# A change to a kernel

A Trainium2 kernel in raw Bass. Each change is traced through the code before it is run; then its result is given, and at the end why.

## The inputs

From the reference program:

~~~python
D_MODEL = 2048
BATCH = 1
SEQ = 256
DEPTH = 1
CHUNK = 64
N_MEM = 256
MIX_WIDTH = D_MODEL
W_A = MIX_WIDTH // 2
G_A = 8
GA_DIM = W_A // G_A
SGU_BLOCK = 128
W_B = MIX_WIDTH - W_A
H_B = 8
DH_B = W_B // H_B
Q_BLOCK = 128
X_HEADS = 4
X_DH = D_MODEL // X_HEADS
D_FF = 5632
EPS = 1e-6
kernel_name = "hybrid_sgu_stickbreak_macaron_block"
_drawn_inputs = setup_inputs
def setup_inputs(seed: int = 0) -> dict:
    key = jax.random.key(seed)
    ks = jax.random.split(key, 32)
    f32 = jnp.float32
    def w(k, shape, fan_in):
        return jax.random.normal(k, shape, f32) * (fan_in ** -0.5)
    def gain(k, shape):
        return 1.0 + 0.05 * jax.random.normal(k, shape, f32)
    L = DEPTH
    return {
        "x": jax.random.normal(ks[0], (BATCH, SEQ, D_MODEL), f32),
        "mem": jax.random.normal(ks[1], (BATCH, N_MEM, D_MODEL), f32),
        "ffn1_norm": gain(ks[2], (L, D_MODEL)),
        "ffn1_w_in": w(ks[3], (L, D_MODEL, 2 * D_FF), D_MODEL),
        "ffn1_w_out": w(ks[4], (L, D_FF, D_MODEL), D_FF),
        "mix_norm": gain(ks[5], (L, D_MODEL)),
        "w_mix_in": w(ks[6], (L, D_MODEL, 2 * W_A + 3 * W_B), D_MODEL),
        "ln_v_gain": gain(ks[7], (L, W_A)),
        "ln_v_bias": 0.02 * jax.random.normal(ks[8], (L, W_A), f32),
        "spatial_w": w(ks[9], (L, G_A, SGU_BLOCK, SGU_BLOCK), SGU_BLOCK),
        "spatial_b": 1.0 + 0.1 * jax.random.normal(ks[10], (L, G_A, SGU_BLOCK), f32),
        "gnorm_a": gain(ks[11], (L, W_A)),
        "gnorm_b": gain(ks[12], (L, W_B)),
        "w_mix_out": w(ks[13], (L, MIX_WIDTH, D_MODEL), MIX_WIDTH),
        "cross_norm": gain(ks[14], (L, D_MODEL)),
        "mem_norm": gain(ks[15], (L, D_MODEL)),
        "w_cq": w(ks[16], (L, D_MODEL, D_MODEL), D_MODEL),
        "w_ckv": w(ks[17], (L, D_MODEL, 2 * D_MODEL), D_MODEL),
        "w_co": w(ks[18], (L, D_MODEL, D_MODEL), D_MODEL),
        "ffn2_norm": gain(ks[19], (L, D_MODEL)),
        "ffn2_w_in": w(ks[20], (L, D_MODEL, 2 * D_FF), D_MODEL),
        "ffn2_w_out": w(ks[21], (L, D_FF, D_MODEL), D_FF),
        "final_norm": gain(ks[22], (D_MODEL,)),
    }
def setup_inputs(seed=0):
    import zlib
    import numpy as np
    out = dict(_drawn_inputs(seed))
    spreads = {}
    factors = {'ln_v_gain': 3.582,
     'ln_v_bias': 8.0,
     'cross_norm': 8.0,
     'mem_norm': 8.0,
     'ffn2_norm': 4.025}
    for name, (base, spread) in spreads.items():
        noise = np.random.default_rng([zlib.crc32(name.encode()), seed]).standard_normal(out[name].shape)
        drawn = base * np.exp(spread * noise) if base else spread * noise
        out[name] = __import__('jax').numpy.asarray(drawn.astype(out[name].dtype))
    for name, factor in factors.items():
        out[name] = (out[name] * factor).astype(out[name].dtype)
    return out
~~~

## The kernel

This version passes the check below. Parts that the changes do not touch are left out, as marked.

~~~python
from contextlib import ExitStack
import concourse.bass as bass
from concourse import mybir
from concourse.alu_op_type import AluOpType as ALU
P = 128
D = 2048
TOK = 256
FF = 5632
W_GROUP = 1024
HEADS_B = 8
EPS = 1e-6
CH = 512
NT = TOK // P
UK = 2
RING = 4
DC = D // CH
KT = D // P
U8 = KT // UK
FKT = FF // P
U22 = FKT // UK
WARM = 8
FJ = FF // CH
OUT_SCALE = float(D) ** -0.5
PAIR = 2 * U8
FAST = 2
def pair_order():
    plain = [(0, u) for u in range(FAST, U8)] + [(1, u) for u in range(FAST, U8)]
    order = []
    for s in range(FAST):
        order += [("fast", s), ("fast", s)] + plain[:2]
        plain = plain[2:]
    return order + plain
PAIR_ORDER = pair_order()
FAST_AT = [PAIR_ORDER.index(("fast", s)) for s in range(FAST)]
FAST_END = FAST_AT[-1] + 2
# ... lines 36 to 42 stand in the diff
CKV = MIX_IN + 10 * U8
MIX_OUT = CKV + 2 * DC * U8
CQ = MIX_OUT + DC * U8
CO = CQ + DC * U8
FFN2_IN = CO + DC * U8
FFN2_OUT = FFN2_IN + 2 * FJ * U8
UNITS = FFN2_OUT + DC * U22
MIX_COLS = [1024, 1536, 0, 512, 2048, 3072, 2560, 3584, 4096, 4608]
CKV_COLS = [D + CH * c for c in range(DC)] + [CH * c for c in range(DC)]
FILLS = [("x", U8), ("hid1", FJ), ("h1", DC), ("ya0", 1), ("ya1", 1), ("yb0", 1), ("yb1", 1),
         ("h2", DC)] + [(f"cq{k}", 1) for k in range(DC)] + [("h3", DC), ("hid2", FJ)]
PE_FILLS = [("h2", 1)]
TURNS = [("hid1", FJ), ("h1", DC), ("qk", 4), ("ya0", 1), ("ya1", 1), ("ck0", 1), ("yb0", 1),
         ("ck1", 1), ("yb1", 1), ("ck2", 1), ("ck3", 1), ("h2", DC - 1)] + [(f"cq{k}", 1) for k in range(DC)] + [
         ("h3", DC), ("hid2", FJ)]
AUX = ["sgu0", "sgu1"]
for _j in range(4):
    AUX += [f"z{_j}", f"cum{_j}", f"av{_j}"]
AUX += ["s0", "pt0", "o0", "s1", "pt1", "o1", "s2", "pt2", "o2", "s3", "pt3", "o3"]
STATS = ["x", "h1", "ln0", "ln1", "mem", "ya", "yb", "h2", "h3", "out0", "out1"]
SQUARES = [("x", DC), ("h1", DC), ("mem", DC), ("ya", 2), ("yb", 2), ("h2", DC), ("h3", DC),
           ("out", DC - 1)]
GAIN_ROWS = [("mix_norm", 16), ("gnorm_a", 8), ("gnorm_b", 8), ("cross_norm", 16), ("mem_norm", 16),
             ("ffn2_norm", 16), ("spatial_b", 8), ("ffn1_norm", 16)]
GAIN_AT = {}
for _name, _rows in GAIN_ROWS:
    GAIN_AT[_name] = sum(r for _, r in GAIN_ROWS[:len(GAIN_AT)])
N_GAINS = sum(r for _, r in GAIN_ROWS)
FIRST_GAIN = GAIN_AT["ffn1_norm"]
STAGED = [("qk", 4), ("ck", DC), ("cq", DC)]
# ... lines 73 to 110 left out
def encoder_block(nc, x, x_cols, mem, mem_cols, first_cols, ws_cols, ffn1_w_in, ffn1_w_out, w_mix_in,
# ... lines 112 to 118 left out
    with ctx:
# ... lines 120 to 139 left out
        with ExitStack() as early:
# ... lines 141 to 143 left out
            mix_hi = [sb(f"mix_hi{s}", [P, 3, P], f32r, early) for s in range(FAST)]
# ... lines 145 to 147 left out
        a_hi = sb("a_hi", [P, KT, TOK], f32r)
        a_lo = sb("a_lo", [P, KT, TOK], f32r)
        b_hi = sb("b_hi", [P, KT, TOK], f32r)
        b_lo = sb("b_lo", [P, KT, TOK], f32r)
# ... lines 152 to 154 left out
        stage = sb("stage", [P, NT, CH])
# ... lines 156 to 169 left out
        with ExitStack() as region:
            sb("early_hid_hi", [P, FKT - KT - 4, TOK], f32r, region)
            mix_lo += [sb(f"mix_lo{s}", [P, 3, P], f32r, region) for s in range(1, FAST)]
            sb("gap_hid", [P, 4 * TOK - (FAST - 1) * 3 * P], f32, region)
            sb("early_hid_lo", [P, FKT - KT - 4, TOK], f32r, region)
            shared = sb("shared", [P, NT, CH], f32, region)
# ... lines 176 to 205 left out
        def k_hi(head):
            return a_hi[:, 4 * head:4 * head + 4]
        def v_hi(head):
            return a_lo[:, 4 * head:4 * head + 4].rearrange("p (m b) n -> p m (b n)", m=NT)
# ... lines 210 to 212 left out
        aux = ctx.enter_context(nc.psum_tensor("aux", [P, 2, CH], f32))
# ... lines 214 to 249 left out
        silu_done = sem("silu_done")
# ... lines 251 to 296 left out
        mix_ready = sem("mix_ready")
        mix_hi_done = sem("mix_hi_done")
        mix_lo_done = sem("mix_lo_done")
# ... lines 300 to 313 left out
        dve_self = sem("dve_self")
# ... lines 315 to 318 left out
        silus = {FFN1_IN: 0, FFN2_IN: FJ}
        fast_pairs = {FFN1_IN: 0, FFN2_IN: FJ - 1}
        def fast_count(base, j, s):
            return FAST * fast_pairs[base] - FAST + s + FAST * j
        def fast_done(base):
            return base + PAIR * (FJ - 1) + FAST_END
        def loads_of(base, j, p):
            return 16 * (slot_loads(base, p % RING) + p // RING + rate(p, PAIR) * j) + 16
        @block.sync
        def _(eng):
# ... lines 329 to 373 left out
            def ffn_in(w, base, hid, late=None, last=None):
                if base == FFN1_IN:
# ... lines 376 to 387 left out
                with eng.Fori(1, FJ) as j:
                    for p in range(PAIR):
                        if p == SEND_AT:
                            send(number(TURNS, hid) - 1 + j, stage[:], hid_done, silus[base] + j)
                        if p == SEND_AT + 1:
                            fetch(number(TURNS, hid) - 1 + j, first=base == FFN1_IN)
                        load(w, PAIR * j + p, base + PAIR * j, p)
            def h_again(in_base, q):
                if in_base == FFN1_IN:
# ... lines 397 to 401 left out
            def ffn_out(w, base, hid, in_base, name):
                for u in range(U22):
# ... lines 404 to 407 left out
                    if u == U8:
                        send(number(TURNS, hid, FJ - 1), stage[:], hid_done, silus[in_base] + FJ)
# ... lines 410 to 420 left out
            ffn_in(ffn1_w_in, FFN1_IN, "hid1")
            ffn_out(ffn1_w_out, FFN1_OUT, "hid1", FFN1_IN, "h1")
# ... lines 423 to 459 left out
            ffn_in(ffn2_w_in, FFN2_IN, "hid2", late=from_h("h3", DC - 2), last=from_h("h3", DC - 1))
            ffn_out(ffn2_w_out, FFN2_OUT, "hid2", FFN2_IN, None)
# ... lines 462 to 471 left out
        def _(eng):
            steps = [0]
            def chain(ins):
                steps[0] += 1
                ins.then_inc(pool_self, 1)
                eng.wait_ge(pool_self, steps[0])
            eng.memset(ones[:], 1.0).then_inc(ones_set, 1)
            chain(eng.memset(ident[:], 0.0))
# ... lines 480 to 487 left out
            chain(eng.memset(minus_half[:], -0.5))
# ... lines 489 to 493 left out
            def affine(half):
# ... lines 495 to 501 left out
                chain(last)
# ... lines 503 to 511 left out
            eng.wait_ge(w_used, fast_done(FFN1_IN))
# ... lines 513 to 544 left out
            eng.wait_ge(w_used, fast_done(FFN2_IN))
# ... lines 546 to 554 left out
        def _(eng):
            steps = [0]
            def chain(ins):
                steps[0] += 1
                ins.then_inc(act_self, 1)
                eng.wait_ge(act_self, steps[0])
# ... lines 561 to 575 left out
            def x_hi(u):
                eng.wait_ge(x_t_in[u], 16)
                for k in range(UK * u, UK * u + UK):
                    last = eng.activation(a_hi[:, k], x_t[:, k], ACT.Copy,
# ... lines 580 to 582 left out
            def mem_part_hi(q):
                eng.wait_ge(mem_t_in[q], 16)
                for k in range(4 * q, 4 * q + 4):
                    last = eng.activation(b_hi[:, k], mem_t[:, k], ACT.Copy,
# ... lines 587 to 609 left out
            def mix_parts_hi(base, s, hi, used):
                eng.wait_ge(mix_ready, FAST * (fast_pairs[base] > 0) + s + 1)
# ... lines 612 to 615 left out
            def ffn_in(base, rs, first, hid, first_hi):
                def silu(gate_used):
                    eng.wait_ge(stat_out, stat(rs) + 1)
                    eng.wait_ge(w_used, gate_used)
                    eng.wait_ge(mix_lo_done, FAST * (fast_pairs[base] > 0) + FAST)
# ... lines 621 to 623 left out
                    last.then_inc(silu_done, 1)
                def fast_hi(j, s):
                    p = FAST_AT[s]
                    eng.wait_ge(t1_done, fast_count(base, j, s) + 1)
                    split(base, j, p, PAIR)
# ... lines 629 to 632 left out
                    split(base, j, p + 1, PAIR)
                def pair(j, hid_dst):
                    for s in range(FAST):
                        fast_hi(j, s)
                        split(base, j, FAST_AT[s] + 2, PAIR)
                        if s == FAST - 1:
                            fill_hi(turned, number(TURNS, hid) + j, hid_dst, src=stage4)
                        split(base, j, FAST_AT[s] + 3, PAIR)
                    for p in range(4 * FAST, PAIR - 3):
                        split(base, j, p, PAIR)
                    eng.wait_ge(w_used, base + PAIR * j + FAST_END)
                    eng.activation(copy_p1, sum_p1, ACT.Copy).then_inc(p1_copied, 1)
                    split(base, j, PAIR - 3, PAIR)
                    split(base, j, PAIR - 2, PAIR)
# ... lines 647 to 650 left out
                    last.then_inc(silu_done, 1)
                    split(base, j, PAIR - 1, PAIR)
# ... lines 653 to 670 left out
                                    h_hi[:, bass.ds(4 * n - 4, 4), :], gain - 4 + 4 * n)
            eng.dma_start(arrived[:, FIRST_GAIN:N_GAINS + TOK], first_cols[:, FIRST_GAIN:]
                          ).then_inc(gains_in, 16)
            eng.dma_start(x_t[:, 1], x_cols[:, 1]).then_inc(x_t_in[0], 16)
            eng.wait_ge(ones_set, 1)
            eng.activation(nmax[:, 0:1], ones[:, 0:1], ACT.Copy).then_inc(act_self, 1)
            steps[0] += 1
            def first_pair_of_x(silu):
                for p in range(2 * U8):
                    if p == 0:
                        eng.wait_ge(first_w_in[0], 16)
                        eng.activation(w_hi[:, 0, 0], raw[:, 0, 0], ACT.Copy).then_inc(first_hi, 1)
                        eng.wait_ge(gains_in, 16)
                        eng.wait_ge(x_t_in[0], 16)
                        eng.activation(a_hi[:, 1], x_t[:, 1], ACT.Copy,
                                       scale=gains[:, FIRST_GAIN + 1:FIRST_GAIN + 2]).then_inc(t_hi, 1)
                        eng.wait_ge(w_loaded[0], 16)
                        eng.activation(w_hi[:, 0, 1], raw[:, 0, 1], ACT.Copy).then_inc(w_hi_done, 1)
                        continue
                    if p in X_AT:
                        x_hi(X_AT.index(p))
                    if p < HALVED:
                        eng.wait_ge(first_w_in[p], 16)
                        eng.activation(w_hi[:, p, 0], raw[:, p, 0], ACT.Copy).then_inc(first_hi, 1)
                        eng.wait_ge(w_loaded[p], 16)
                        eng.activation(w_hi[:, p, 1], raw[:, p, 1], ACT.Copy).then_inc(w_hi_done, 1)
                        continue
                    split(FFN1_IN, p // U8, p % U8, wait=p >= RING)
                    if 10 <= p < 10 + DC:
# ... lines 700 to 707 stand in the diff
            eng.wait_ge(other_gains_in, 16)
            ffn_out(FFN1_OUT, "hid1", "h1", a_hi, GAIN_AT["mix_norm"])
            def gelu(c, done):
                eng.wait_ge(w_used, done)
                for t in range(NT):
                    last = eng.activation(uv[:, t, MIX_COLS[c]:MIX_COLS[c] + CH], acc[:, NT * (c % 2) + t],
                                          ACT.Gelu_apprx_tanh, scale=rstd[:, stat("h1"), t:t + 1])
                last.then_inc(gelu_done, 1)
            for c in range(10):
                first = MIX_IN + U8 * c
                for u in range(U8):
                    split(MIX_IN, c, u, after_long=c == 0)
                    if u == 0 and c == 2:
                        eng.wait_ge(stat_out, stat("h1") + 1)
                        gelu(0, MIX_IN + HEAD_END)
                    if u == 1 and 2 <= c <= 5:
                        mem_part_hi(c - 2)
                    if u == 0 and c == 4:
                        eng.wait_ge(ws_done, 1)
                        eng.activation(ws_hi[:], ws_t[:], ACT.Copy).then_inc(ws_hi_done, 1)
                    if u == 4 and 4 <= c <= 5:
                        half = c - 4
                        eng.wait_ge(v_affine, half + 1)
                        if half == 1:
                            eng.wait_ge(aux_full, AUX.index("sgu0") + 1)
                        at = W_GROUP + half * CH
                        eng.activation(gv_hi[:], uv[:, :, at:at + CH], ACT.Copy).then_inc(gv_hi_done, 1)
                    if u == 6 and 5 <= c <= 6:
                        eng.wait_ge(ya_done, c - 4)
# ... lines 737 to 749 left out
                    if u == 2 and c == 1:
                        fill_hi(turned, number(TURNS, "h1", 3) + 1, a_hi[:, 3 * 4:4 * 4],
                                GAIN_AT["mix_norm"] + 3 * 4)
            for c in range(2 * DC):
                first = CKV + U8 * c
                for u in range(U8):
# ... lines 756 to 764 left out
                    if (c, u) in Y_AT:
                        q = Y_AT.index((c, u))
                        fill_hi(turned, number(TURNS, Y_FILLS[q]) + 1, a_hi[:, 4 * q:4 * q + 4], Y_GAINS[q])
# ... lines 768 to 774 left out
                    if u == 5 and c < 4:
                        eng.wait_ge(z_done, c + 1)
                        chain(eng.activation(sp[:], z[:], ACT.Abs))
                        chain(eng.activation(sp[:], sp[:], ACT.Exp, scale=-1.0))
# ... lines 779 to 785 left out
            def turned_h2_hi(n):
                fill_hi(turned, number(TURNS, "h2", n) + 1, b_hi[:, 4 * n:4 * n + 4],
# ... lines 788 to 819 left out
            def head_out_hi(head):
                eng.wait_ge(aux_full, AUX.index(f"o{head}") + 1)
                eng.activation(a_hi[:, 4 * head:4 * head + 4], aux4, ACT.Copy).then_inc(o_hi, 1)
            for c in range(DC):
                for u in range(U8):
# ... lines 825 to 846 left out
                    if u == 6 and c == 0:
                        fill_hi(t_full, number(PE_FILLS, "h2") + 1, b_hi[:, 3 * 4:4 * 4],
                                GAIN_AT["cross_norm"] + 3 * 4)
            def turned_h3_hi(k):
                fill_hi(turned, number(TURNS, "h3", k) + 1, b_hi[:, 4 * k:4 * k + 4],
# ... lines 852 to 858 left out
                if u == 7:
                    queries_hi(3)
                if u % U8 == 5:
                    prob_t_hi(2 + u // U8)
                if u == 2:
                    exponentials(2)
                if u == 3:
                    to_stage(CQ + U8 * 3, 1, "h2", sent, 16 * number(TURNS, "cq2") + 16)
                if u == 6:
                    head_out_hi(2)
                if u == U8 + 2:
                    exponentials(3)
                if u == U8 + 6:
                    head_out_hi(3)
            for c in range(2, DC):
                for u in range(U8):
                    split(CO, c, u)
                    if u == 3 and c == 2:
                        residual_squares("h3", 0)
                    if u == 4:
                        residual_squares("h3", c - 1)
                    if (c, u) in H3_AT:
                        turned_h3_hi(H3_AT.index((c, u)))
            def first_pair_of_h3(silu):
                for p in range(2 * U8):
                    split(FFN2_IN, p // U8, p % U8)
                    if (DC, p) in H3_AT:
                        turned_h3_hi(H3_AT.index((DC, p)))
                    if p == 4:
# ... lines 888 to 895 stand in the diff
            ffn_out(FFN2_OUT, "hid2", "out", None, None)
            def last_square(t, count, cols):
                eng.wait_ge(last_done, count)
                if t:
                    eng.wait_ge(last_sq, 1)
                eng.activation(junk[:, cols], h[:, t, slice(D - CH + cols.start, D - CH + cols.stop)],
                               ACT.Square, scale=OUT_SCALE, accum_out=out_sq[:, t, DC:DC + 1]
                               ).then_inc(last_sq, 1)
            last_square(0, 1, slice(0, CH))
            eng.wait_ge(out_rstd, 1)
            for n in range(DC):
                if n == DC - 1:
                    eng.wait_ge(last_scaled, 1)
                src = stage[:, 0] if n == DC - 1 else h[:, 0, n * CH:(n + 1) * CH]
                eng.activation(h[:, 0, n * CH:(n + 1) * CH], src, ACT.Copy,
                               scale=rstd[:, stat("out0"), 0:1]).then_inc(out_act, 1)
            last_square(1, 2, slice(0, CH // 2))
            eng.wait_ge(out_rstd, 2)
            cols = slice(2 * CH, 3 * CH)
            chain(eng.activation(h[:, 1, cols], h[:, 1, cols], ACT.Copy, scale=rstd[:, stat("out1"), 0:1]))
            eng.dma_start(out[0, P:2 * P, cols], h[:, 1, cols]).then_inc(out_stored, 16)
        @block.vector
        def _(eng):
            steps = [0]
            def chain(ins):
                steps[0] += 1
                ins.then_inc(dve_self, 1)
                eng.wait_ge(dve_self, steps[0])
            def split(u, count):
# ... lines 925 to 937 left out
            def x_lo(u):
                eng.wait_ge(t_hi, split_number("x", u) + 1)
                for k in range(UK * u, UK * u + UK):
                    g = GAIN_AT["ffn1_norm"] + k
                    last = eng.scalar_tensor_tensor(
                        out=a_lo[:, k], in0=x_t[:, k], scalar=gains[:, g:g + 1],
                        in1=a_hi[:, k].bitcast(f32), op0=ALU.mult, op1=ALU.subtract)
                last.then_inc(t_read, 1)
            def mem_part_lo(q):
                eng.wait_ge(mem_hi, q + 1)
                for k in range(4 * q, 4 * q + 4):
                    g = GAIN_AT["mem_norm"] + k
                    last = eng.scalar_tensor_tensor(
                        out=b_lo[:, k], in0=mem_t[:, k], scalar=gains[:, g:g + 1],
                        in1=b_hi[:, k].bitcast(f32), op0=ALU.mult, op1=ALU.subtract)
# ... lines 953 to 965 left out
            def mean_square(name, quarters, width):
                eng.wait_ge(sq_done, number(SQUARES, name, quarters - 1) + 1)
                k = stat(name)
                chain(eng.tensor_reduce(out=tot[:, k, 0:NT], in_=sq[:, k, :, 0:quarters], axis=AX,
# ... lines 970 to 978 left out
            def mix_parts(s, hi, lo):
                whole = stage4[:, 0:2].rearrange("p a (b n) -> p (a b) n", b=2)
                parts = stage4[:, 2:4].rearrange("p a (b n) -> p (a b) n", b=2)
                chain(eng.tensor_tensor(stage4[:, 0:2], hi[:, UK * s:UK * s + UK].bitcast(f32),
                                        lo[:, UK * s:UK * s + UK].bitcast(f32), ALU.add))
                chain(eng.tensor_tensor(parts[:, 0:2], whole[:, 1:2].broadcast_to([P, 2, P]), whole[:, 0::3],
                                        ALU.subtract))
                chain(eng.tensor_tensor(parts[:, 2], parts[:, 1], whole[:, 0], ALU.subtract))
                eng.tensor_tensor(parts[:, 3], parts[:, 2], whole[:, 2], ALU.add).then_inc(mix_ready, 1)
            def mix_parts_lo(base, s, hi, lo):
                eng.wait_ge(mix_hi_done, FAST * (fast_pairs[base] > 0) + s + 1)
                parts = stage4[:, 2:4].rearrange("p a (b n) -> p (a b) n", b=2)
                eng.tensor_tensor(mix_lo[s][:], parts[:, 0:3], mix_hi[s][:].bitcast(f32), ALU.subtract)
                eng.tensor_tensor(lo[:, UK * s, P:TOK], parts[:, 3], hi[:, UK * s, P:TOK].bitcast(f32),
                                  ALU.subtract).then_inc(mix_lo_done, 1)
            def ffn_in(base, rs, first, hid, first_hi, first_lo):
                def up_drained(j):
                    eng.wait_ge(gate_read, silus[base] + 1 + j)
                    eng.wait_ge(w_used, base + PAIR + PAIR * j)
                    eng.tensor_tensor(shared[:], acc[:, NT:2 * NT], shared[:], ALU.subtract).then_inc(up_read, 1)
                def hidden(j):
                    eng.wait_ge(up_read, silus[base] + 1 + j)
                    eng.wait_ge(silu_done, silus[base] + 1 + j)
                    for t in range(NT):
                        last = eng.scalar_tensor_tensor(
                            out=stage[:, t], in0=shared[:, t], scalar=rstd[:, stat(rs), t:t + 1],
# ... lines 1005 to 1019 left out
                def unit_lo(j, p):
                    split(p, base + PAIR * j + p)
# ... lines 1022 to 1026 left out
                                      ).then_inc(t_lo_done, 1)
                    unit_lo(j, FAST_AT[s] + 1)
                def pair(j, hi, lo):
                    done = fast_pairs[base] + j
                    for s in range(FAST):
                        fast_lo(j, s)
                        if s == FAST - 1:
                            turn(number(TURNS, hid) - 1 + j, stage4)
                        unit_lo(j, FAST_AT[s] + 2)
                        if s == 0:
                            up_drained(j - 1)
                        if s == FAST - 1:
                            fill_lo(split_number(hid) - 1 + j, lo, hi, src=stage4)
                        unit_lo(j, FAST_AT[s] + 3)
                        if s == 0:
                            hidden(j - 1)
                    for p in range(4 * FAST, PAIR - 3):
                        unit_lo(j, p)
                    eng.wait_ge(p1_copied, done)
                    eng.tensor_tensor(shared[:, 0], sum_p6, copy_p1, ALU.add).then_inc(p6_added, 1)
                    unit_lo(j, PAIR - 3)
                    eng.wait_ge(p6_added, done)
                    eng.tensor_tensor(shared[:, 1], shared[:, 0], sum_p7, ALU.subtract).then_inc(p7_added, 1)
                    eng.wait_ge(w_used, base + PAIR * j + GATE_END)
                    eng.tensor_tensor(stage[:, 0], acc[:, 0], copy_p1, ALU.add)
                    eng.wait_ge(p7_added, done)
                    eng.tensor_tensor(stage[:, 1], acc[:, 1], shared[:, 1], ALU.add).then_inc(gate_added, 1)
                    unit_lo(j, PAIR - 2)
                    eng.wait_ge(gate_added, done)
                    p5 = sum_p5.rearrange("p (a n) -> p a n", a=1).broadcast_to([P, NT, CH])
# ... lines 1057 to 1065 stand in the diff
                    pair(j, hid_hi[:, bass.ds(4 * j - 4 - KT, 4), :],
                         hid_lo[:, bass.ds(4 * j - 4 - KT, 4), :])
                return up_drained, hidden
            def ffn_out(base, hidden, hid, name, hi, lo, gain):
                for u in range(U22):
                    split(u, base + u)
                    if u == 2:
                        hidden[0](FJ - 1)
                    if u == 3:
                        hidden[1](FJ - 1)
                    if u == U8:
                        turn_fill(hid, FJ - 1, number(TURNS, hid, FJ - 1))
                    if u == U8 + 1:
                        fill_lo(split_number(hid, FJ - 1), hid_lo[:, FKT - KT - 4:FKT - KT],
                                hid_hi[:, FKT - KT - 4:FKT - KT])
                if name == "out":
                    eng.wait_ge(fin_in, 16)
                    eng.wait_ge(h_back, 16 * DC)
                else:
                    for q in range(DC):
                        eng.wait_ge(x_in[q], 32)
                with eng.Fori(1, DC) as n:
                    for u in range(U22):
                        split(u, base + U22 * n + u)
                        if u == 3:
                            eng.wait_ge(w_used, base + U22 * n)
                            if hi is not None:
                                eng.wait_ge(sent, 16 * number(TURNS, hid, FJ - 1) + 16 * n)
                            else:
                                eng.wait_ge(sent, 16 * number(TURNS, hid, FJ - 1) + 16)
# ... lines 1096 to 1110 left out
                            fill_lo(split_number(name) - 1 + n, lo[:, bass.ds(4 * n - 4, 4), :],
                                    hi[:, bass.ds(4 * n - 4, 4), :], gain - 4 + 4 * n)
            eng.wait_ge(gains_in, 16)
            eng.sem_inc(res_done, 1)
            def first_pair_of_x():
                for p in range(2 * U8):
                    if p == 0:
                        eng.tensor_scalar(a_hi[:, 0], first_x, gains[:, FIRST_GAIN:FIRST_GAIN + 1], None, ALU.mult
                                          ).then_inc(first_x_hi, 1)
                        for k, src, ready in ((0, first_x, first_x_hi), (1, x_t[:, 1], t_hi)):
                            eng.wait_ge(ready, 1)
                            eng.scalar_tensor_tensor(
                                out=a_lo[:, k], in0=src, scalar=gains[:, FIRST_GAIN + k:FIRST_GAIN + k + 1],
                                in1=a_hi[:, k].bitcast(f32), op0=ALU.mult, op1=ALU.subtract
                                ).then_inc((first_lo, t_read)[k], 1)
                            eng.wait_ge((first_hi, w_hi_done)[k], 1)
                            eng.tensor_tensor(w_lo[:, 0, k], raw[:, 0, k], w_hi[:, 0, k].bitcast(f32),
                                              ALU.subtract).then_inc((first_lo, w_lo_done)[k], 1)
                        continue
                    if p in X_AT:
                        x_lo(X_AT.index(p))
                    if p < HALVED:
                        eng.wait_ge(first_hi, 1 + p)
                        eng.tensor_tensor(w_lo[:, p, 0], raw[:, p, 0], w_hi[:, p, 0].bitcast(f32),
                                          ALU.subtract).then_inc(first_lo, 1)
                        eng.wait_ge(w_hi_done, p + 1)
                        eng.tensor_tensor(w_lo[:, p, 1], raw[:, p, 1], w_hi[:, p, 1].bitcast(f32),
                                          ALU.subtract).then_inc(w_lo_done, 1)
                        continue
# ... lines 1140 to 1149 stand in the diff
            def normalise_v(half):
                v = uv[:, :, W_GROUP + half * CH:W_GROUP + (half + 1) * CH]
                k = stat(f"ln{half}")
                eng.wait_ge(gelu_done, half + 1)
                for t in range(NT):
                    for g in range(4):
                        last = eng.bn_stats(out=bn[:, 4 * t + g], in_=v[:, t, g * P:(g + 1) * P])
                chain(last)
                for i in range(8):
                    last = eng.bn_aggr(out=mv[:, i], in_=bn[:, i])
                chain(last)
                eng.tensor_scalar(tot[:, k, 0:8], mv[:, :, 1], 1.0, EPS, ALU.mult, ALU.add
                                  ).then_inc(stat_in, 1)
            def apply_v(half):
                v = uv[:, :, W_GROUP + half * CH:W_GROUP + (half + 1) * CH]
                k = stat(f"ln{half}")
                eng.wait_ge(stat_out, k + 1)
                for t in range(NT):
                    for g in range(4):
                        i = 4 * t + g
                        grp = v[:, t, g * P:(g + 1) * P]
                        last = eng.tensor_scalar(grp, grp, mv[:, i, 0:1], rstd[:, k, i:i + 1],
                                                 ALU.subtract, ALU.mult)
                last.then_inc(v_norm, 1)
            def gate_half(half):
                eng.wait_ge(aux_full, AUX.index(f"sgu{half}") + 1)
                eng.wait_ge(gelu_done, 3 + half)
                for g in range(4):
                    u = uv[:, :, (4 * half + g) * P:(4 * half + g + 1) * P]
                    m = aux4[:, g].rearrange("p (t c) -> p t c", t=NT)
# ... lines 1180 to 1182 left out
                chain(last)
                eng.sem_inc(ya_done, 1)
                eng.sem_inc(aux_read, 1)
            for c in range(10):
                first = MIX_IN + U8 * c
                for u in range(U8):
# ... lines 1189 to 1225 left out
                    if u == 2 and c == 1:
                        fill_lo(split_number("h1", 3), a_lo[:, 12:16], a_hi[:, 12:16],
# ... lines 1228 to 1234 left out
            def masked_softplus(j):
# ... lines 1236 to 1238 left out
                chain(eng.scalar_tensor_tensor(out=sp[:], in0=z[:], scalar=0.0, in1=sp[:],
# ... lines 1240 to 1245 left out
            for c in range(2 * DC):
                first = CKV + U8 * c
                for u in range(U8):
# ... lines 1249 to 1255 left out
                    if u == 1 and 1 <= c <= 4:
# ... lines 1257 to 1262 left out
                        chain(last)
# ... lines 1264 to 1268 left out
                    if (c, u) in Y_AT:
                        q = Y_AT.index((c, u))
                        fill_lo(split_number(Y_FILLS[q]), a_lo[:, 4 * q:4 * q + 4],
                                a_hi[:, 4 * q:4 * q + 4], Y_GAINS[q])
# ... lines 1273 to 1278 left out
                    if u == 3 and 1 <= c <= 4:
                        eng.wait_ge(aux_full, AUX.index(f"av{c - 1}") + 1)
                        mixed = aux[:, 0].rearrange("p (a t d) -> p a t d", a=2, t=NT)
                        for t in range(NT):
                            dst = vb[:, t, 2 * P * (c - 1):2 * P * c].rearrange("p (a d) -> p a d", a=2)
                            last = eng.tensor_copy(dst, mixed[:, :, t])
                        chain(last)
# ... lines 1286 to 1293 left out
                    if u == 5 and c < 4:
                        eng.wait_ge(aux_full, AUX.index(f"z{c}") + 1)
                        chain(eng.tensor_scalar(z[:], aux[:, :, 0:384], P ** -0.5, None, ALU.mult))
# ... lines 1297 to 1303 left out
            def turned_h2_lo(n):
                g = 4 * n
                fill_lo(split_number("h2", n), b_lo[:, g:g + 4], b_hi[:, g:g + 4],
# ... lines 1307 to 1319 left out
            def row_maxima(head):
                eng.wait_ge(aux_full, AUX.index(f"s{head}") + 1)
                chain(eng.tensor_reduce(out=nmax[:], in_=aux4[:, 0:NT], axis=AX, op=ALU.max))
                eng.tensor_scalar(nmax[:], nmax[:], -float(CH) ** -0.5, None, ALU.mult).then_inc(nmax_done, 1)
            def normalise(head):
                eng.wait_ge(prob_exp, head + 1)
                chain(eng.reciprocal(esum[:], esum[:]))
                for t in range(NT):
                    last = eng.tensor_scalar(prob[:, t], prob[:, t], esum[:, t:t + 1], None, ALU.mult)
                chain(last)
# ... lines 1330 to 1347 left out
            def head_out_lo(head):
                eng.wait_ge(o_hi, head + 1)
                g = 4 * head
                eng.tensor_tensor(a_lo[:, g:g + 4], aux4, a_hi[:, g:g + 4].bitcast(f32), ALU.subtract
# ... lines 1352 to 1355 left out
            for c in range(DC):
                first = CQ + U8 * c
                for u in range(U8):
# ... lines 1359 to 1379 left out
                    if u == 6 and c == 0:
                        mean_square("h2", DC, D)
                        fill_lo(split_number("h2", 3), b_lo[:, 12:16], b_hi[:, 12:16],
                                GAIN_AT["cross_norm"] + 12)
            def turned_h3(c, u):
# ... lines 1385 to 1387 left out
                if (c, u) in H3_AT:
                    k = H3_AT.index((c, u))
                    fill_lo(split_number("h3", k), b_lo[:, 4 * k:4 * k + 4],
                            b_hi[:, 4 * k:4 * k + 4], GAIN_AT["ffn2_norm"] + 4 * k)
# ... lines 1392 to 1398 left out
                    turn_q(3)
                if u % U8 == 2:
                    row_maxima(2 + u // U8)
                if u % U8 == 3:
                    normalise(2 + u // U8)
                if u % U8 == 5:
                    prob_t_lo(2 + u // U8)
                if u % U8 == 6:
                    head_out_lo(2 + u // U8)
            for c in range(2, DC):
                for u in range(U8):
                    split(u, CO + U8 * c + u)
                    if (c, u) == (2, 1):
                        residual(CO + 2 * U8 - 2, 0, 0)
                    if (c, u) == (2, 3):
                        residual(CO + 2 * U8, 1, 1)
                    if (c, u) == (3, 3):
                        residual(CO + U8 * 3, 0, 2)
                    turned_h3(c, u)
            def first_pair_of_h3():
                for p in range(2 * U8):
                    split(p % U8, FFN2_IN + p)
                    if p < U8:
                        turned_h3(DC, p)
                    if p == 3:
                        residual(FFN2_IN, 1, DC - 1)
                    if p == 6:
                        mean_square("h3", DC, D)
                    if p == 9:
                        turn_fill("h3", DC - 1, number(TURNS, "h3", DC - 1))
# ... lines 1429 to 1438 stand in the diff
                c = h[:, t, slice(D - CH + cols.start, D - CH + cols.stop)]
                eng.scalar_tensor_tensor(out=c, in0=acc[:, NT + t, cols], scalar=0.5, in1=c, op0=ALU.mult,
                                         op1=ALU.add).then_inc(last_done, 1)
            def last_mean(t, parts):
                eng.wait_ge(sq_done, number(SQUARES, "out", DC - 2) + 1)
                eng.wait_ge(eps_set, 1)
                eng.wait_ge(last_sq, t + 1)
                k = stat(f"out{t}")
                eng.tensor_reduce(out=tot[:, k, 0:1], in_=out_sq[:, t, 0:1 + parts], axis=AX, op=ALU.add
                                  ).then_inc(out_stat, 1)
            eng.wait_ge(last_ready, 1)
            last_residual(0, slice(0, CH))
            eng.wait_ge(last_done, 1)
            eng.tensor_tensor(stage[:, 0], h[:, 0, D - CH:D], final_gain[:, 0, D - CH:D], ALU.mult
                              ).then_inc(last_scaled, 1)
            last_mean(0, DC)
            eng.wait_ge(last_ready, 2)
            last_residual(1, slice(0, CH // 2))
            last_residual(1, slice(CH // 2, CH))
            eng.wait_ge(last_ready, 3)
            eng.wait_ge(last_done, 3)
            half = h[:, 1, D - CH // 2:D]
            eng.scalar_tensor_tensor(out=half, in0=aux[:, 0, 0:CH // 2], scalar=0.5, in1=half, op0=ALU.mult,
                                     op1=ALU.add).then_inc(last_done, 1)
            eng.wait_ge(last_done, 4)
            chain(eng.scalar_tensor_tensor(out=stage[:, 1, 0:CH // 2], in0=half, scalar=1.0 / D, in1=half,
                                           op0=ALU.mult, op1=ALU.mult, accum_out=out_sq[:, 1, DC + 1:DC + 2]))
            last_mean(1, DC + 1)
            eng.wait_ge(out_rstd, 2)
            for cols in OUT_DVE[:2]:
# ... lines 1469 to 1475 left out
        def _(eng):
# ... lines 1477 to 1497 left out
            def ffn_in(base, hi, lo, first):
# ... lines 1499 to 1504 left out
                    return hi[:, k, rows], lo[:, k, rows]
                def ring_block(p, i):
                    return w_hi[:, p % RING, i], w_lo[:, p % RING, i]
                def sum_block(i):
                    return t_hi_part[:, i], t_lo_part[:, i]
                def fast(j, s):
                    p = FAST_AT[s]
                    unit = base + PAIR * j + p
                    start, stop = s == 0, s == FAST - 1
                    s3, s1, s2 = [(mix_hi[s][:, i], mix_lo[s][:, i]) for i in range(3)]
                    eng.wait_ge(w_lo_done, unit + 1)
                    three(sum_p1, block_of(UK * s, 0), ring_block(p, 1), start, stop)
                    three(sum_p5, s1, ring_block(p, 0), start, stop).then_inc(w_used, 1)
                    eng.wait_ge(t_lo_done, fast_count(base, j, s) + 1)
                    three(sum_p7, s3, sum_block(0), start, stop)
                    three(sum_p6, s2, sum_block(1), start, stop)
                    three(acc[:, 1], block_of(UK * s + 1, 1), sum_block(2), start, False).then_inc(t_used, 1)
                    eng.wait_ge(w_lo_done, unit + 2)
                    three(acc[:, 0], block_of(UK * s + 1, 0), ring_block(p + 1, 0), start, False)
                    if s == 0:
                        eng.wait_ge(up_read, silus[base] + j)
                    three(acc[:, NT], block_of(UK * s, 1), ring_block(p + 1, 1), start, False).then_inc(w_used, 1)
                def plain(j, p):
                    side, u = PAIR_ORDER[p]
                    eng.wait_ge(w_lo_done, base + PAIR * j + p + 1)
                    for i in range(UK):
                        for t in range(NT):
                            start = p == UP_START and i == 0 and t == 1
                            stop = u == U8 - 1 and i == UK - 1
# ... lines 1534 to 1539 stand in the diff
                    for p in range(PAIR):
                        if p in FAST_AT:
                            fast(j, FAST_AT.index(p))
                        elif PAIR_ORDER[p][0] != "fast":
                            plain(j, p)
            def ffn_out(base, in_base, hi, lo, hid, name):
                def k_tile(k):
                    return (hi[:, k], lo[:, k]) if k < KT else (hid_hi[:, k - KT], hid_lo[:, k - KT])
                def unit(n, u, acc_at):
                    products(base + U22 * n + u, u % RING, lambda i: k_tile(UK * u + i), acc_at,
                             u == 0, u == U22 - 1)
                eng.wait_ge(gate_read, silus[in_base] + FJ)
                eng.wait_ge(t_read, number(FILLS, hid, FJ - 2) + 1)
                for u in range(U22):
                    if u == U22 - 2:
                        eng.wait_ge(t_read, number(FILLS, hid, FJ - 1) + 1)
                    unit(0, u, 0)
                with eng.Fori(1, DC if name != "out" else DC - 1) as n:
                    eng.wait_ge(res_done, number(RESIDUAL, name) - 1 + n)
                    for u in range(U22):
                        unit(n, u, n % 2)
                if name != "out":
                    return
                n = DC - 1
                eng.wait_ge(res_done, number(RESIDUAL, name) - 1 + n)
                for u in range(U22 - RING):
                    unit(n, u, n % 2)
                for t in range(NT):
                    rows = slice(t * P, (t + 1) * P)
                    dst = acc[:, NT * (n % 2) + t]
# ... lines 1570 to 1601 left out
            def by_part(p, tiles, x_hi_in, w_hi_in, x_lo_in, w_lo_in):
# ... lines 1603 to 1611 left out
                part(a_hi, w_hi, start=True)
                eng.wait_ge(*x_lo_in)
                part(a_lo, w_hi)
                eng.wait_ge(*w_lo_in)
                return part(a_hi, w_lo)
            def first_pair_of_x():
                by_part(0, [0], (first_x_hi, 1), (first_hi, 1), (first_lo, 1), (first_lo, 2))
                by_part(0, [1], (t_hi, 1), (w_hi_done, 1), (t_read, 1), (w_lo_done, 1)).then_inc(w_used, 1)
                for p in range(1, 2 * U8):
# ... lines 1621 to 1632 left out
                    products(FFN1_IN + p, p % RING,
                             lambda i: (a_hi[:, UK * u + i], a_lo[:, UK * u + i]), side, False, u == U8 - 1)
            ffn_in(FFN1_IN, a_hi, a_lo, first_pair_of_x)
            ffn_out(FFN1_OUT, FFN1_IN, b_hi, b_lo, "hid1", "h1")
# ... lines 1637 to 1644 left out
            head_pair(MIX_IN, a_hi, a_lo, "h1")
            for c in range(2, 10):
# ... lines 1647 to 1651 left out
                for u in range(U8):
                    unit_d(first, u, a_hi, a_lo, c % 2)
# ... lines 1654 to 1668 left out
            for c in range(2 * DC):
# ... lines 1670 to 1674 left out
                for u in range(U8):
                    if c == 0 and u % 2 == 0:
                        eng.wait_ge(mem_lo, u // 2 + 1)
                    unit_d(first, u, b_hi, b_lo, c % 2)
# ... lines 1679 to 1702 left out
                    if u == 7 and c < 4:
# ... lines 1704 to 1706 left out
                        mixed = aux[:, 0].rearrange("p (a t d) -> p a t d", a=2, t=NT)
                        for a in range(2):
                            head = slice((2 * c + a) * P, (2 * c + a + 1) * P)
                            eng.matmul(mixed[:, a, 0], ex[:, a, 0:P], vb[:, 0, head], start=True,
                                       stop=True)
                            eng.matmul(mixed[:, a, 1], ex[:, a, P:TOK], vb[:, 0, head], start=True,
                                       stop=False)
                            last = eng.matmul(mixed[:, a, 1], ex[:, a, TOK:384], vb[:, 1, head],
                                              start=False, stop=True)
                        last.then_inc(aux_full, 1)
            for c in range(DC):
# ... lines 1718 to 1722 left out
                for u in range(U8):
                    if c == 0 and u % 2 == 0:
                        eng.wait_ge(t_read, number(FILLS, Y_FILLS[u // 2]) + 1)
                    unit_d(first, u, a_hi, a_lo, c % 2)
# ... lines 1727 to 1763 left out
            for c in range(DC):
# ... lines 1765 to 1769 left out
                for u in range(U8):
                    if c == 0 and u % 2 == 0:
                        eng.wait_ge(t_read, number(FILLS, "h2", u // 2) + 1)
                    unit_d(first, u, b_hi, b_lo, c % 2)
# ... lines 1774 to 1782 left out
            for pos, (c, u) in enumerate(CO_PAIR):
# ... lines 1784 to 1787 left out
                products(CO + pos, pos % RING,
                         lambda i: (a_hi[:, UK * u + i], a_lo[:, UK * u + i]), c, u == 0, u == U8 - 1)
# ... lines 1790 to 1795 left out
            for c in range(2, DC):
                eng.wait_ge(res_done, number(RESIDUAL, "h3", c - 2) + 1)
                for u in range(U8):
                    unit_d(CO + U8 * c, u, a_hi, a_lo, c % 2)
            ffn_in(FFN2_IN, b_hi, b_lo, lambda: head_pair(FFN2_IN, b_hi, b_lo, "h3"))
            ffn_out(FFN2_OUT, FFN2_IN, a_hi, a_lo, "hid2", "out")
# ... lines 1802 to 1875 left out
~~~

## The check

Each version is built for the chip and then run in the instruction-level simulator with its race detector on. The run must end, and the outputs must be finite and agree with the reference within bounds. A version can fail by a data race, a semaphore race, a deadlock, NaN or inf, wrong values, a read of memory that it has not written, or a refusal by the build. The simulator fills memory that was never written with NaN and refuses most reads of bytes that still belong to an earlier tile. The race detector takes semaphore waits and drains, with what follows from them, as order. Queue order serves between TensorE's matmuls and transposes, except in the row-tile case below; on another engine it does not order a compute instruction's write after an earlier compute instruction's read, whatever the distance. It also counts as data races, when nothing orders them, two engines on one PSUM bank and 32-partition quadrant, reads included; two matmuls from different row tiles of one tiling mode into one bank and quadrant; and two Pool instructions in which different Q7 cores both read or both write the same 16 partitions, the cores being counted from each operand's start partition. A wait on an engine's compute instruction covers its earlier compute instructions. Most reads of SBUF or PSUM bytes last written under another tensor's name are refused, padding included.

## Change 1, to the kernel above

~~~diff
--- before.py
+++ after.py
@@ -36,7 +36,7 @@
 GATE_END = PAIR_ORDER.index((0, U8 - 1)) + 1
 UP_START = PAIR_ORDER.index((1, FAST))
 SEND_AT = 7
-MIX_AT = [9, 11, 13][:FAST]
+MIX_AT = [12, 14, 10][:FAST]
 FFN1_IN = 0
 FFN1_OUT = FFN1_IN + 2 * FJ * U8
 MIX_IN = FFN1_OUT + DC * U22
@@ -700,8 +700,8 @@
                         q = p - 10
                         eng.wait_ge(x_in[q], 16)
                         squares("x", q, h[:, :, q * CH:(q + 1) * CH])
-                    if p in MIX_AT:
-                        s = MIX_AT.index(p)
+                    if p - 1 in MIX_AT:
+                        s = MIX_AT.index(p - 1)
                         mix_parts_hi(FFN1_IN, s, a_hi, FIRST_PAIR.index((1, s)) + 1)
                 silu(FFN1_IN + FIRST_PAIR.index((0, U8 - 1)) + 1)
             ffn_in(FFN1_IN, "x", first_pair_of_x, "hid1", b_hi)
@@ -888,8 +888,8 @@
                         residual_squares("h3", DC - 1)
                     if p == 10:
                         turned_h3_hi(DC - 1)
-                    if p in MIX_AT:
-                        s = MIX_AT.index(p)
+                    if p - 1 in MIX_AT:
+                        s = MIX_AT.index(p - 1)
                         mix_parts_hi(FFN2_IN, s, b_hi, HEAD_PAIR.index((1, s)) + 1)
                 silu(FFN2_IN + HEAD_END)
             ffn_in(FFN2_IN, "h3", first_pair_of_h3, "hid2", a_hi)
@@ -1057,9 +1057,9 @@
                     eng.tensor_tensor(shared[:], shared[:], p5, ALU.subtract).then_inc(gate_read, 1)
                     unit_lo(j, PAIR - 1)
                 first()
-                chain(eng.memset(shared[:], 0.0))
-                eng.wait_ge(silu_done, silus[base] + 1)
                 eng.sem_inc(gate_read, 1)
+                mixed = (a_hi, a_lo) if base == FFN1_IN else (b_hi, b_lo)
+                mix_parts_lo(base, MIX_AT.index(PAIR - 2), *mixed)
                 with eng.Fori(1, DC + 1) as j:
                     pair(j, first_hi[:, bass.ds(4 * j - 4, 4), :], first_lo[:, bass.ds(4 * j - 4, 4), :])
                 with eng.Fori(DC + 1, FJ) as j:
@@ -1140,10 +1140,12 @@
                     split(p, p)
                     if p == 10 + DC:
                         mean_square("x", DC, D)
+                    if p - 2 in MIX_AT:
+                        mix_parts_lo(FFN1_IN, MIX_AT.index(p - 2), a_hi, a_lo)
                     if p in MIX_AT:
                         mix_parts(MIX_AT.index(p), a_hi, a_lo)
-                    if p - 1 in MIX_AT:
-                        mix_parts_lo(FFN1_IN, MIX_AT.index(p - 1), a_hi, a_lo)
+                    if p == 8:
+                        chain(eng.memset(shared[:], 0.0))
             hidden = ffn_in(FFN1_IN, "x", first_pair_of_x, "hid1", b_hi, b_lo)
             eng.wait_ge(other_gains_in, 16)
             ffn_out(FFN1_OUT, hidden, "hid1", "h1", a_hi, a_lo, GAIN_AT["mix_norm"])
@@ -1429,10 +1431,12 @@
                     if p == 10:
                         fill_lo(split_number("h3", 3), b_lo[:, 12:16], b_hi[:, 12:16],
                                 GAIN_AT["ffn2_norm"] + 12)
+                    if p - 2 in MIX_AT:
+                        mix_parts_lo(FFN2_IN, MIX_AT.index(p - 2), b_hi, b_lo)
                     if p in MIX_AT:
                         mix_parts(MIX_AT.index(p), b_hi, b_lo)
-                    if p - 1 in MIX_AT:
-                        mix_parts_lo(FFN2_IN, MIX_AT.index(p - 1), b_hi, b_lo)
+                    if p == 8:
+                        chain(eng.memset(shared[:], 0.0))
             hidden = ffn_in(FFN2_IN, "h3", first_pair_of_h3, "hid2", a_hi, a_lo)
             ffn_out(FFN2_OUT, hidden, "hid2", "out", None, None, None)
             def last_residual(t, cols):
@@ -1534,6 +1538,7 @@
                             last = three(acc[:, NT * side + t], block_of(UK * u + i, t), ring_block(p, i), start, stop)
                     last.then_inc(w_used, 1)
                 first()
+                eng.wait_ge(silu_done, silus[base] + 1)
                 eng.wait_ge(mix_lo_done, FAST * (fast_pairs[base] > 0) + FAST)
                 with eng.Fori(1, FJ) as j:
                     eng.wait_ge(gate_read, silus[base] + j)
~~~

### Trace

1. The hunks in order.
 - `MIX_AT` goes from [9, 11] to [12, 14] (cut to FAST = 2).
 - ACT, first pair of x: `mix_parts_hi` now runs when `p - 1 in MIX_AT`. It touches `mix_hi`, `a_hi`, `mix_ready`, `mix_hi_done`.
 - ACT, first pair of h3: the same with `b_hi`.
 - DVE `ffn_in`: the memset of `shared` and the wait on `silu_done` leave. `sem_inc(gate_read, 1)` stays, and one `mix_parts_lo` is added after it.
 - DVE, first pair of x: `mix_parts_lo` at `p - 2`, placed before `mix_parts`, and a chained memset of `shared` at p == 8.
 - DVE, first pair of h3: the same with `b_hi`, `b_lo`.
 - PE `ffn_in`: a new wait on `silu_done` at `silus[base] + 1` before the wait on `mix_lo_done`.

2. Constants. U8 = 8, PAIR = 16, FAST = 2. `PAIR_ORDER` is fast0, fast0, (0,2), (0,3), fast1, fast1, (0,4) to (0,7), (1,2) to (1,7). Hence FAST_AT = [0, 4], FAST_END = 6, GATE_END = 10, UP_START = 10. `MIX_AT.index(PAIR - 2)` is index(14) = 1, which exists.

3. Is every part made exactly once? DVE: p = 12 gives `mix_parts(0)`. p = 14 gives `mix_parts_lo(0)`, then `mix_parts(1)`. p = 16 is outside the loop, and the line after `first()` supplies `mix_parts_lo(1)`. ACT: p = 13 gives hi(0) and p = 15 gives hi(1). The `continue` arms of the x loop cover only p == 0 and p < HALVED. `split(..., wait=p >= RING)` follows them; HALVED is not printed, but p = 8 lies beyond a four-slot ring. `mix_lo_done` gains 2 per FFN, and the waits ask for 2, then 4. The counts close.

4. Does `mix_parts(1)` overwrite `stage4` while `mix_parts_lo(0)` reads it? DVE queue order does not order that write after the read. `mix_parts(1)` first writes `stage4[:, 0:2]` through `chain`, while lo(0) reads `stage4[:, 2:4]`, which is disjoint. The chain's wait on `dve_self` covers the earlier lo(0) instructions, so the later writes to `parts` are ordered. The last read of `stage4[:, 0:2]` in `mix_parts(0)` increments `mix_ready`. ACT waits on that, and lo(0) then waits on `mix_hi_done`. ACT's hi(0) read of `parts` is covered by the same `mix_hi_done`. Closed.

5. Does a part change a tile that the first pair still multiplies? ACT passes `FIRST_PAIR.index((1, s)) + 1` or its HEAD_PAIR counterpart as `used`. The body at 612 to 615 is left out, but the arguments are unchanged and the writes come later. `mix_parts_lo` writes `lo[:, UK * s, P:TOK]` after `mix_hi_done`. Tiles 2 and 3, which `mix_parts(1)` reads at p = 14, are not touched by part 0, whose tiles are 0 and 1.

6. Can the staggered order deadlock? ACT after split(13) waits for `mix_ready` 1, which DVE gives after split(12). That needs w_hi only up to unit 12. DVE split(14) needs ACT split(14), which follows hi(0). lo(0) then finds `mix_hi_done` 1, and `mix_parts(1)` gives `mix_ready` 2. ACT split(15) and hi(1) follow. DVE split(15) needs ACT split(15), which stands before hi(1). DVE does not wait for hi(1) until all 16 splits are issued, so PE is never starved by it. For s = 0 the old place at DVE p = 10 already allowed the `used` count to be met with fewer splits. No cycle.

7. Does the end of the first pair deadlock? ACT `silu` waits on `mix_lo_done` at the base count plus 2. lo(1) now runs after `first()` with no `silu_done` wait on DVE before it. Had that wait stayed ahead of lo(1), the two would have waited on each other; the diff removes it. PE waits on `silu_done` only after `first()`, and ACT's `silu` needs nothing from PE beyond that. The chain is hi(1), lo(1), silu, PE loop. It closes.

8. Is `gate_read` still sound without the silu wait? In the passing code it told PE that the first silu had read acc banks 0 and 1. PE now gets that from `silu_done` >= 1 in FFN1 and >= 12 in FFN2, as FFN1 yields 1 + 10 = 11. PE's j = 1 wait on `gate_read` is 1 or 12, met by the `sem_inc` alone: the next increment, at the end of DVE `pair(1)`, needs `w_used` from PE's pair 1. DVE's `up_drained(0)` waits for the same value, which it has already added. `hidden(0)` waits for `silu_done` itself before it writes `stage`. No second increment can meet either wait.

9. Could DVE now run ahead into something ACT's silu reads? Before `hidden(0)`, printed DVE work writes low parts of the ring and `shared`. `up_drained(0)` reads `acc[:, NT:2 * NT]` in banks 2 and 3 after `w_used` reaches base + 16. The silu body is left out, but the gate sides in printed PE code are `acc[:, 0:NT]`, banks 0 and 1. The Trainium skill's PSUM page makes a collision one of bank and quadrant, so these do not meet. `fast_lo`'s middle is left out, and nothing printed ties it to silu.

10. `stage` itself: the left-out silu lines wait for `mix_lo_done`, so a write there follows both lo parts. lo(1) reads `parts`, and its second instruction carries the increment, which covers the first. PE, which needs `mix_hi[1]`, `mix_lo[1]`, waits for the same count.

11. Is the memset at p = 8 too early? `shared` is first read by `up_drained(0)`, long after, and the chain waits for the write. No printed instruction between p = 8 and that read writes `shared`; the mix parts use `stage4`. In FFN1 the bytes are fresh under this name. `region` is an ExitStack, and by size its tail lines up with `hid_lo[:, 24:28]`: 24 + 1.5 + 2.5 + 24 KiB, then 4 KiB. For FFN2 those hidden tiles were consumed in FFN1's output product, far behind DVE's waits.

12. Might another overlay of those bytes still be in use at p = 8? Lines 176 to 205 are left out. In FFN2, `mean_square` at p = 6 holds a `chain`, which covers older DVE reads, and the splits follow PE through the ring. In FFN1 a source such as `x_t`, if placed there, would be read by `x_lo` with no printed DVE self-wait before the memset. Its placement is not printed, so this remains open and is not a finding.

13. Chain counting: `steps` advances at trace time in straight code. The moved memset and `mix_parts` stay outside the `Fori` loops, so the `dve_self` values stay in order. `mix_parts_lo` uses no chain. Operands are the same SBUF views as in the passing code.

14. Weighing. Nothing printed fails. The riskiest new access is the rewrite of `stage4` by `mix_parts(1)` right after lo(0) reads it, closed by the `dve_self` wait on its first `chain`. The delayed lo(1) is closed by silu and PE both waiting on `mix_lo_done`. The remaining doubt is an unprinted overlay of `shared`. The forecast is a pass.

Verdict before the run: it passes the check (chance of passing: 83 in 100).

### Result

The version passed the check.

## Why change 1 passed

A near version failed with a data race:

~~~text
RaceCondition: Single-core race (core 0)
READ(stage) without proper synchronization with prior op WRITE(stage) which is DVE instruction #46, but this READ is only synchronized with DVE instructions through #45.
Prior Instruction I-4432 : DVE TensorTensor wait:S[dve_self]>=8 out=[dt.float32@stage_set+896:[[1024, 128], [1, 128]]] in=[dt.float32@stage_set+768:[[1024, 128], [1, 128]], dt.float32@stage_set+256:[[1024, 128], [1, 128]]] op=AluOpType.add  update:S[mix_ready]++1
[cut]
~~~

From that version to this one:

~~~diff
--- before.py
+++ after.py
@@ -1141,8 +1141,8 @@
                     if p == 10 + DC:
                         mean_square("x", DC, D)
+                    if p - 2 in MIX_AT:
+                        mix_parts_lo(FFN1_IN, MIX_AT.index(p - 2), a_hi, a_lo)
                     if p in MIX_AT:
                         mix_parts(MIX_AT.index(p), a_hi, a_lo)
-                    if p - 2 in MIX_AT:
-                        mix_parts_lo(FFN1_IN, MIX_AT.index(p - 2), a_hi, a_lo)
                     if p == 8:
                         chain(eng.memset(shared[:], 0.0))
@@ -1432,8 +1432,8 @@
                         fill_lo(split_number("h3", 3), b_lo[:, 12:16], b_hi[:, 12:16],
                                 GAIN_AT["ffn2_norm"] + 12)
+                    if p - 2 in MIX_AT:
+                        mix_parts_lo(FFN2_IN, MIX_AT.index(p - 2), b_hi, b_lo)
                     if p in MIX_AT:
                         mix_parts(MIX_AT.index(p), b_hi, b_lo)
-                    if p - 2 in MIX_AT:
-                        mix_parts_lo(FFN2_IN, MIX_AT.index(p - 2), b_hi, b_lo)
                     if p == 8:
                         chain(eng.memset(shared[:], 0.0))
~~~

The riskiest point is p = 14 on DVE, where `MIX_AT` = [12, 14] makes two calls fall together. `mix_parts_lo(..., 0)` must read the part-0 values in `stage4[:, 2:4]`, and `mix_parts(1)` then refills those bytes. `if p - 2 in MIX_AT:` stands first. The reads are in place before the refill, and the `chain` on the first write of `mix_parts(1)`, which touches only `stage4[:, 0:2]`, waits past them before `parts` is written.

The near version put `mix_parts` first. Its last instruction writes `parts[:, 3]` (offset 896) and increments only `mix_ready`; the chain before it covers DVE up to #45. The following `mix_parts_lo` for part 0 waits for `mix_hi_done` at 1, met by the earlier part's hi, so nothing orders its read of `parts[:, 3]` after #46. The message names the write; the reader is likely that second `tensor_tensor`. `dve_self` >= 8 agrees with the printed FFN1 chains: memset 1, part 0 three, mean square 1, part 1 three. The values would also be part 1's, which was not run.

The message points to the rule: on DVE, a read of what an earlier DVE instruction wrote needs a wait or an explicit drain that covers the write. The Trainium skill's VectorE page likewise says that the DRAIN does not make a same-engine read-after-write safe.

On a chip. No chip run of this version is shown, and a pass in the simulator leaves that open.

The trace in hindsight. The forecast was right. Step 4 decided it: it took lo(0) before `mix_parts(1)` and closed the refill with the `dve_self` wait; it did not name the reversed order as the hazard. Steps 6 to 8 recount correctly: `gate_read` waits of 1 and 12, and 1 + 10 = 11 `silu_done` increments in FFN1. Step 5 rested on unprinted lines 612 to 615, steps 9 and 10 on the unprinted silu body, and steps 11 and 12 on the unprinted overlay of `shared`. The pass settles for the simulator that the memset at p = 8 meets no pending read.

To carry over. When a change spaces a producer and a delayed consumer so that the next round's producer falls on the same iteration, check that the consumer of the old buffer contents is issued first and that a wait separates its reads from the refill.
